# A change to a kernel

A Trainium2 kernel in Tile. Each change is traced through the code before it is run; then its result is given, and at the end why.

## The inputs

From the reference program:

~~~python
D_MODEL = 1024
BATCH = 1
SEQ = 128
DEPTH = 1
DEC_BATCH = 1
DEC_SEQ = 512
PAST_LEN = 128
GRID_W = 64
H_A = 8
DK = 64
DV = 64
W_A = H_A * DV
W_B = 512
CONV_W = 3
CHUNK = 64
D_FF = ((8 * D_MODEL // 3 + 255) // 256) * 256
N_IN = 3 * H_A * DK + W_A + 2 * H_A + 2 * H_A + 3 * W_B + 2 * D_MODEL
SPLITS = tuple(np.cumsum([3 * H_A * DK, W_A, 2 * H_A, 2 * H_A, 3 * W_B]).tolist())
EPS = 1e-6
kernel_name = "hybrid_deltanet_shortconv_diffusion_step"
_drawn_inputs = setup_inputs
def setup_inputs(seed: int = 0) -> dict:
    key = jax.random.key(seed)
    ks = jax.random.split(key, 20)
    nrm = lambda k, shape, s: jax.random.normal(k, shape, jnp.float32) * s
    dt = jnp.exp(jax.random.uniform(ks[10], (DEPTH, 2, H_A), jnp.float32,
                                    np.log(1e-3), np.log(1e-1)))
    return {
        "x_prompt": nrm(ks[0], (BATCH, SEQ, D_MODEL), 1.0),
        "x_sample": nrm(ks[1], (DEC_BATCH, DEC_SEQ, D_MODEL), 1.0),
        "state_delta": nrm(ks[2], (DEC_BATCH, DEPTH, 2, H_A, DK, DV), 0.05),
        "c": nrm(ks[3], (DEC_BATCH, D_MODEL), 1.0),
        "c_ctx": nrm(ks[4], (D_MODEL,), 1.0),
        "w_mod": nrm(ks[5], (DEPTH, D_MODEL, 6 * D_MODEL), 0.5 * D_MODEL ** -0.5),
        "b_mod": nrm(ks[6], (DEPTH, 6 * D_MODEL), 0.02),
        "norm_gains": 1.0 + nrm(ks[7], (DEPTH, 4, D_MODEL), 0.02),
        "w_in": nrm(ks[8], (DEPTH, D_MODEL, N_IN), D_MODEL ** -0.5),
        "conv_qkv": nrm(ks[9], (DEPTH, CONV_W, 3 * H_A * DK), CONV_W ** -0.5),
        "a_log": jnp.log(jax.random.uniform(ks[11], (DEPTH, 2, H_A), jnp.float32, 1.0, 16.0)),
        "dt_bias": dt + jnp.log(-jnp.expm1(-dt)),
        "onorm": 1.0 + nrm(ks[12], (DEPTH, DV), 0.02),
        "conv_sc": nrm(ks[13], (DEPTH, CONV_W, W_B), CONV_W ** -0.5),
        "w_branch_a": nrm(ks[14], (DEPTH, W_A, D_MODEL), W_A ** -0.5),
        "w_branch_b": nrm(ks[15], (DEPTH, W_B, D_MODEL), W_B ** -0.5),
        "w_out": nrm(ks[16], (DEPTH, D_MODEL, D_MODEL), D_MODEL ** -0.5),
        "w_ffn_in": nrm(ks[17], (DEPTH, D_MODEL, 2 * D_FF), D_MODEL ** -0.5),
        "w_ffn_out": nrm(ks[18], (DEPTH, D_FF, D_MODEL), D_FF ** -0.5),
    }
def setup_inputs(seed=0):
    import zlib
    import numpy as np
    out = dict(_drawn_inputs(seed))
    spreads = {}
    factors = {'state_delta': 8.0, 'onorm': 8.0}
    for name, (base, spread) in spreads.items():
        noise = np.random.default_rng([zlib.crc32(name.encode()), seed]).standard_normal(out[name].shape)
        drawn = base * np.exp(spread * noise) if base else spread * noise
        out[name] = __import__('jax').numpy.asarray(drawn.astype(out[name].dtype))
    for name, factor in factors.items():
        out[name] = (out[name] * factor).astype(out[name].dtype)
    return out
~~~

## The kernel

This version passes the check below. Parts that the changes do not touch are left out, as marked.

~~~python
# ... lines 1 to 4 stand in the diff
import concourse.tile as tile
from concourse import mybir
F32 = mybir.dt.float32
F32R = mybir.dt.float32r
I32 = mybir.dt.int32
AF = mybir.ActivationFunctionType
ALU = mybir.AluOpType
AX = mybir.AxisListType
PSUM = bass.MemoryType.PSUM
DRAM = bass.MemoryType.DRAM
P = 128
D = 1024
KT = D // P
CTX = 128
LAT = 512
TOK = CTX + LAT
NT = TOK // P
HALF = TOK // 2
# ... lines 23 to 26 left out
DFF = 2816
FT = DFF // P
EPS = 1e-6
NEG = -1.0e30
NIN_T = 45
class Kernel:
    def __init__(self, ctx, tc, ins, outs, dbg=None):
        self.tc, self.nc, self.ctx = tc, tc.nc, ctx
        self.I, self.O = ins, outs
        self.dbg = dbg or (lambda name, ap: None)
    def split(self, raw, shape, tag, pool=None, bufs=None):
        nc = self.nc
        pool = pool or self.wpool
        kw = {} if bufs is None else {"bufs": bufs}
        hi = pool.tile(shape, F32R, name=tag + "h", tag=tag + "h", **kw)
        lo = pool.tile(shape, F32R, name=tag + "l", tag=tag + "l", **kw)
        n = shape[1] // 2
        for s in (slice(0, n), slice(n, 2 * n)):
            nc.scalar.copy(out=hi[:, s], in_=raw[:, s])
            nc.vector.tensor_tensor(out=lo[:, s], in0=raw[:, s], in1=hi[:, s].bitcast(F32), op=ALU.subtract)
        return hi, lo
    def load_w(self, src, shape):
        raw = self.wpool.tile(shape, F32, name="wr", tag="wr")
        self.nc.sync.dma_start(out=raw, in_=src)
        return self.split(raw, shape, "w")
    def rsqrt(self, out, x, pool, n, tag):
        nc = self.nc
        xh = pool.tile([P, n], F32, name=tag + "xh", tag=tag + "xh")
        t = pool.tile([P, n], F32, name=tag + "t", tag=tag + "t")
        nc.vector.tensor_scalar(out=xh, in0=x, scalar1=-0.5, scalar2=None, op0=ALU.mult)
        nc.vector.tensor_scalar(out=out.bitcast(I32), in0=x.bitcast(I32), scalar1=-0.5,
                                scalar2=1597463007.0, op0=ALU.mult, op1=ALU.add)
        for _ in range(3):
            nc.vector.tensor_tensor(out=t, in0=out, in1=out, op=ALU.mult)
            nc.vector.tensor_tensor(out=t, in0=t, in1=xh, op=ALU.mult)
            nc.vector.scalar_tensor_tensor(out=out, in0=t, scalar=1.5, in1=out,
                                           op0=ALU.add, op1=ALU.mult)
    def mm3(self, out, ah, al, bh, bl, start, stop):
        mm = self.nc.tensor.matmul
        mm(out, lhsT=ah, rhs=bh, start=start, stop=False)
        mm(out, lhsT=ah, rhs=bl, start=False, stop=False)
        mm(out, lhsT=al, rhs=bh, start=False, stop=stop)
    def gemm_cm(self, w, xT, half, kt=KT):
        ps = self.psd.tile([P, 512], F32, name="d", tag="d")[:, 0:HALF]
        sl = slice(half * HALF, (half + 1) * HALF)
        for k in range(kt):
            self.mm3(ps, w[0][:, k, :], w[1][:, k, :], xT[0][:, k, sl], xT[1][:, k, sl],
                     k == 0, k == kt - 1)
        return ps
    def constants(self):
# ... lines 77 to 81 left out
        ident = c.tile([P, P], F32, name="ident")
        nc.gpsimd.affine_select(out=ident, in_=ones, pattern=[[-1, P]], compare_op=ALU.is_equal,
                                fill=0.0, base=0, channel_multiplier=1)
        self.ident = ident
# ... lines 86 to 111 left out
    def cond(self):
        nc = self.nc
        cv = self.cst.tile([P, KT, 2], F32, name="cv")
        nc.sync.dma_start(out=cv, in_=self.I["c2"])
        th = self.cst.tile([P, KT, 2], F32, name="cth")
        nc.scalar.activation(out=th, in_=cv, func=AF.Tanh, scale=0.5)
        nc.vector.tensor_scalar(out=th, in0=th, scalar1=0.5, scalar2=0.5, op0=ALU.mult, op1=ALU.add)
        nc.vector.tensor_tensor(out=cv, in0=cv, in1=th, op=ALU.mult)
        cs = self.cst.tile([P, KT, 4], F32R, name="cs")
# ... lines 121 to 162 stand in the diff
                                            in1=self.gains[:, gain, :].unsqueeze(2).broadcast_to([P, KT, 2]),
                                            op0=ALU.add, op1=ALU.mult)
        return s
    def rstd(self, xs, pool, tag, eps=EPS, scale=1.0 / D):
        nc = self.nc
        acc = pool.tile([P, len(xs)], F32, name=tag + "acc", tag=tag + "acc", bufs=2)
        for i, x in enumerate(xs):
            junk = pool.tile([P, x.shape[-1]], F32, name=tag + "junk", tag=tag + "junk", bufs=1)
            nc.scalar.activation(out=junk, in_=x, func=AF.Square, accum_out=acc[:, i:i + 1])
        v = pool.tile([P, 1], F32, name=tag + "v", tag=tag + "v", bufs=2)
        if len(xs) == 2:
            nc.vector.tensor_tensor(out=v, in0=acc[:, 0:1], in1=acc[:, 1:2], op=ALU.add)
            nc.vector.tensor_scalar(out=v, in0=v, scalar1=scale, scalar2=eps, op0=ALU.mult, op1=ALU.add)
        else:
            nc.vector.tensor_scalar(out=v, in0=acc, scalar1=scale, scalar2=eps, op0=ALU.mult, op1=ALU.add)
# ... lines 178 to 202 stand in the diff
        pw = self.psw.tile([P, 1024], F32, name="w", tag="w")
        for t in range(NT):
            nc.tensor.transpose(pw[:, t * P:(t + 1) * P], rows[:, t * P:(t + 1) * P], self.ident)
        par = c.tile([P, 2, 16], F32, name="par")
# ... lines 207 to 213 stand in the diff
                                in1=pv[:, :, 0:16], op=ALU.add)
        nc.vector.tensor_scalar(out=x[:, :, 16:32], in0=pv[:, :, 16:32], scalar1=-1.0, scalar2=None, op0=ALU.mult)
        nc.vector.scalar_tensor_tensor(out=u, in0=x, scalar=-1.0, in1=x, op0=ALU.mult, op1=ALU.max)
        nc.scalar.activation(out=u, in_=u, func=AF.Exp, scale=-1.0)
        nc.vector.tensor_scalar(out=w1, in0=u, scalar1=1.0, scalar2=None, op0=ALU.add)
# ... lines 219 to 232 left out
        pg = self.psw.tile([P, 1024], F32, name="w", tag="w")
# ... lines 234 to 257 left out
        egl = c.tile([P, 2, NT, H], F32, name="egl")
        for c2 in range(2):
# ... lines 260 to 266 stand in the diff
            nc.tensor.matmul(pr[32:40, s], lhsT=g[:, 1, t, :], rhs=self.tri[:, 1, :], start=True, stop=True)
            nc.tensor.matmul(pr[64:72, s], lhsT=g[:, 1, t, :], rhs=self.tri[:, 1, :], start=True, stop=False)
            nc.tensor.matmul(pr[64:72, s], lhsT=lnb[:, 1, t, :], rhs=self.ident, start=False, stop=True)
        scr = self.dram.tile([3, 2, H, NT, 64], F32, name="scr")
# ... lines 271 to 279 left out
    def conv(self, src, taps, i, y, off, nrow, ctx):
# ... lines 281 to 288 left out
        if ctx:
            nc.vector.scalar_tensor_tensor(out=y[:, 64:65], in0=src[:, 63:64], scalar=taps[:, 0, i:i + 1],
                                           in1=y[:, 64:65], op0=ALU.mult, op1=ALU.add)
            nc.vector.scalar_tensor_tensor(out=y[:, 63:64], in0=src[:, 64:65], scalar=taps[:, 2, i:i + 1],
                                           in1=y[:, 63:64], op0=ALU.mult, op1=ALU.add)
    def qkv(self, p, hT):
        nc = self.nc
        out = []
# ... lines 297 to 303 stand in the diff
                nc.scalar.activation(out=y[:, o:o + HALF], in_=ps, func=AF.Copy, scale=self.taps[:, 1, i:i + 1])
                self.conv(ps, self.taps, i, y, o, 5, h == 0)
            th = self.ab.tile([P, TOK], F32, name="th", tag="dt", bufs=2)
            nc.scalar.activation(out=th, in_=y, func=AF.Tanh, scale=0.5)
            nc.vector.scalar_tensor_tensor(out=y, in0=th, scalar=1.0, in1=y, op0=ALU.add, op1=ALU.mult)
# ... lines 309 to 315 stand in the diff
        T5 = lambda a: a.rearrange("p (t h x) -> p t h x", t=NT, h=2)
# ... lines 317 to 326 left out
        for j in range(2):
            sq = dn.tile([P, TOK], F32, name="sq", tag="t25")
# ... lines 329 to 338 left out
        for n_, (a, r) in enumerate((("eGB", rk), ("eT", rk), ("eG", rq))):
            for d in range(2):
                nc.vector.tensor_tensor(out=fac[:, n_, d], in0=g[a][:, d, :, h2], in1=r, op=ALU.mult)
        for d in range(2):
            nc.vector.tensor_scalar(out=fac[:, 3, d], in0=g["beta"][:, d, :, h2], scalar1=0.5, scalar2=None, op0=ALU.mult)
        qh = dn.tile([P, TOK], F32, name="qh", tag="t25")
# ... lines 345 to 353 stand in the diff
            nc.vector.tensor_tensor(out=qt[:, :, :, d, :], in0=T5(q), in1=bc(fac[:, 2, d], 64), op=ALU.mult)
            nc.vector.tensor_tensor(out=kl[:, d], in0=T5(k), in1=bc(fac[:, 1, d], 64), op=ALU.mult)
            nc.vector.tensor_tensor(out=bv[:, d], in0=T5(v), in1=bc(fac[:, 3, d], 64), op=ALU.mult)
        kqT = dn.tile([P, 2, TOK], F32, name="kqT", tag="kb")
        for j, x in enumerate((kh, qh)):
            pw = self.psw.tile([P, 1024], F32, name="w", tag="w")
# ... lines 360 to 373 stand in the diff
                                  in_=g["scr"][i, c2, h2].rearrange("h t x -> (h t x)").unsqueeze(0).broadcast_to([64, TOK]))
        pc = lambda a, d: bc(g[a][:, d, :, h2].rearrange("p t h -> p h t"), 64)
        sub = lambda o, a, b: nc.vector.tensor_tensor(out=o, in0=a, in1=b, op=ALU.subtract)
# ... lines 377 to 410 left out
        Md, E = self.Md, self.E
# ... lines 412 to 417 left out
        B = dn.tile([P, 32, 32], F32, name="blk", tag="kb")
        X = dn.tile([P, 32, 32], F32, name="X", tag="qx")
        tmp = dn.tile([P, 256], F32, name="otmp")
# ... lines 421 to 438 left out
        for c2 in range(2):
            s0 = slice(c2 * 64, c2 * 64 + 32)
            s1 = slice(c2 * 64 + 32, c2 * 64 + 64)
# ... lines 442 to 447 left out
        for c2 in range(2):
            s0 = slice(c2 * 64, c2 * 64 + 32)
            s1 = slice(c2 * 64 + 32, c2 * 64 + 64)
# ... lines 451 to 455 left out
            nc.scalar.activation(out=Ev[s0, 0, :, 32:64], in_=pw[s0, 0:320].rearrange("p (m x) -> p m x", x=32),
                                 func=AF.Copy, scale=-1.0)
            nc.vector.tensor_scalar(out=Ev[s1, 1, :, 0:32], in0=pw[s1, 0:320].rearrange("p (m x) -> p m x", x=32),
                                    scalar1=-1.0, scalar2=None, op0=ALU.mult)
# ... lines 460 to 466 stand in the diff
        bc = lambda a, n: a.unsqueeze(len(a.shape)).broadcast_to(list(a.shape) + [n])
        wT = dn.tile([P, 2, NT, 2, 64], F32, name="wT")
        for c2 in range(2):
            s = slice(c2 * 64, c2 * 64 + 64)
# ... lines 471 to 480 left out
        for part in range(2):
# ... lines 482 to 495 left out
        st = self.I["state"]
# ... lines 497 to 500 left out
        for s_ in range(8):
            ns = 2 if s_ < 2 else 1
            hf = s_ % 2
            ps = self.pss.tile([P, 512], F32, name="s", tag="s")
# ... lines 505 to 519 left out
            xs = [x for x in range(ns) if not (x == 0 and s_ == 7)]
# ... lines 521 to 549 left out
        sq = dn.tile([P, TOK], F32, name="sq", tag="o25")
# ... lines 551 to 564 left out
    def zgate(self, p, hT):
        nc = self.nc
        w = self.load_w(self.I["w_in"][13 + p], [P, KT, P])
        for h in range(2):
            s = slice(h * HALF, (h + 1) * HALF)
            ps = self.gemm_cm(w, hT, h)
            th = self.ab.tile([P, HALF], F32, name="zt", tag="dt", bufs=2)
            nc.scalar.activation(out=th, in_=ps, func=AF.Tanh, scale=0.5)
            nc.vector.scalar_tensor_tensor(out=self.zf[:, p, s], in0=th, scalar=1.0, in1=ps, op0=ALU.add, op1=ALU.mult)
    def short(self, i, hT):
        nc = self.nc
        ab = self.ab
        wc = self.load_w(self.I["w_in"][17 + 3 * i], [P, KT, P])
        cx = ab.tile([P, TOK], F32, name="cx", tag="dt", bufs=2)
        y = ab.tile([P, TOK], F32, name="cy", tag="dt", bufs=2)
        for h in range(2):
            ps = self.gemm_cm(wc, hT, h)
            nc.scalar.copy(out=cx[:, h * HALF:(h + 1) * HALF], in_=ps)
        wx = self.load_w(self.I["w_in"][18 + 3 * i], [P, KT, P])
        for h in range(2):
            s = slice(h * HALF, (h + 1) * HALF)
            ps = self.gemm_cm(wx, hT, h)
            nc.vector.tensor_tensor(out=cx[:, s], in0=cx[:, s], in1=ps, op=ALU.mult)
        nc.scalar.activation(out=y, in_=cx, func=AF.Copy, scale=self.tapsc[:, 1, i:i + 1])
        self.conv(cx, self.tapsc, i, y, 0, 10, True)
        wb = self.load_w(self.I["w_in"][19 + 3 * i], [P, KT, P])
        for h in range(2):
            s = slice(h * HALF, (h + 1) * HALF)
# ... lines 593 to 655 stand in the diff
                x = self.qkv(p, hT)
                with first():
                    pre[p] = self.prepare(p, x)
# ... lines 659 to 673 stand in the diff
            self.zgate(3, hT)
# ... lines 675 to 786 stand in the diff
    r["x_prompt"] = f("x_prompt").reshape(CTX, D)
    r["x_sample"] = f("x_sample").reshape(LAT, D)
    r["state"] = f("state_delta").reshape(2, H, DK, DK)
    c2 = np.stack([f("c_ctx").reshape(D), f("c").reshape(D)], axis=-1)
# ... lines 791 to 799 left out
    tiles = [ba]
# ... lines 801 to 808 left out
    r["w_in"] = np.stack([tl(t) for t in tiles])
    r["conv_qkv"] = f("conv_qkv").reshape(3, 12, P).transpose(2, 0, 1)
    r["conv_sc"] = f("conv_sc").reshape(3, 4, P).transpose(2, 0, 1)
    r["a_log"] = f("a_log").reshape(1, 16)
    r["dt_bias"] = f("dt_bias").reshape(1, 16)
    on = f("onorm").reshape(DK)
# ... lines 815 to 827 stand in the diff
    r["sel"] = sel
    return {k: np.ascontiguousarray(v) for k, v in r.items()}
_OUTS = {"y_prompt": (CTX, D), "y_sample": (LAT, D), "state": (2, H, DK, DK)}
def build(nc, arrays, dbg=None):
    ins = {n: nc.dram_tensor(f"in_{n}_dram", a.shape, mybir.dt.from_np(a.dtype), kind="ExternalInput").ap()
           for n, a in arrays.items()}
    outs = {n: nc.dram_tensor(f"out_{n}_dram", s, F32, kind="ExternalOutput").ap() for n, s in _OUTS.items()}
# ... lines 835 to 845 left out
~~~

## The check

Each version is built for the chip and then run in the instruction-level simulator with its race detector on. The run must end, and the outputs must be finite and agree with the reference within bounds. A version can fail by a data race, a semaphore race, a deadlock, NaN or inf, wrong values, a read of memory that it has not written, or a refusal by the build. The simulator fills memory that was never written with NaN and refuses most reads of bytes that still belong to an earlier tile. Tile gives a tile its slot at its first write; tiles of one tag take their slots in the order in which the code first writes them, while other ready work may be reordered; a deadlock over slots is found when the kernel is built.

## Change 1, to the kernel above

~~~diff
--- before.py
+++ after.py
@@ -1,4 +1,4 @@
-import math
+import itertools
 from contextlib import ExitStack
 import numpy as np
 import concourse.bass as bass
@@ -121,42 +121,41 @@
         nc.scalar.copy(out=cs[:, :, 0:2], in_=cv)
         nc.vector.tensor_tensor(out=cs[:, :, 2:4], in0=cv, in1=cs[:, :, 0:2].bitcast(F32), op=ALU.subtract)
         self.cs = cs
-    def mod_rows(self, blk):
-        nc = self.nc
-        ps = [self.psd.tile([P, 512], F32, name="d", tag="d") for _ in range(2)]
+    def mod_job(self, blk, alloc, finish, load=None):
+        nc = self.nc
+        ps = [alloc(), alloc()]
         for k in range(KT):
-            w = self.load_w(self.I["w_mod"][blk, k], [P, D])
+            w = (load or self.load_w)(self.I["w_mod"][blk, k], [P, D])
             for h in range(2):
                 for i in range(2):
                     nc.tensor.matmul(ps[h][0:4, :], lhsT=self.cs[:, k, :], rhs=w[i][:, h * 512:(h + 1) * 512],
                                      start=(k == 0 and i == 0), stop=(k == KT - 1 and i == 1))
+            if k < KT - 1:
+                yield
         for h in range(2):
-            row = self.cst.tile([5, 512], F32, name="mrow", tag="mrow", bufs=1)
+            row = self.cst.tile([5, 512], F32, name="mrow", tag="mrow", bufs=2)
             nc.sync.dma_start(out=row[4:5, :], in_=self.I["b_mod"][blk, :, h * 512:(h + 1) * 512])
             nc.scalar.copy(out=row[0:4, :], in_=ps[h][0:4, :])
-            yield h, row
-    def mod_cm(self, blk, name):
-        nc = self.nc
-        out = self.cst.tile([P, KT, 2], F32, name=name)
-        for h, row in self.mod_rows(blk):
+            finish(h, row)
+        yield
+    def cm_finish(self, out):
+        nc = self.nc
+        def f(h, row):
             ps = self.psd.tile([P, 512], F32, name="d", tag="d")
             for k in range(4):
                 nc.tensor.matmul(ps[:, 2 * k:2 * k + 2], lhsT=row[:, k * P:(k + 1) * P], rhs=self.selb[:, :, 0],
                                  start=True, stop=True)
             nc.scalar.copy(out=out[:, 4 * h:4 * h + 4, :], in_=ps[:, 0:8].rearrange("p (k v) -> p k v", v=2))
-        return out
-    def mod_tm(self, blk, gain, name):
-        nc = self.nc
-        out = self.gtp.tile([P, 2, D], F32, name=name, tag="gt")
-        g = self.gtp.tile([P, D], F32, name="grow", tag="grow")
-        nc.sync.dma_start(out=g, in_=self.I["gains_row"][gain:gain + 1].broadcast_to([P, D]))
-        for h, row in self.mod_rows(blk):
+        return f
+    def tm_finish(self, out, g):
+        nc = self.nc
+        def f(h, row):
             s = slice(h * 512, (h + 1) * 512)
             for v in range(2):
                 ps = self.psd.tile([P, 512], F32, name="d", tag="d")
                 nc.tensor.matmul(ps, lhsT=self.selb[:, v, :], rhs=row, start=True, stop=True)
                 nc.vector.tensor_tensor(out=out[:, v, s], in0=g[:, s], in1=ps, op=ALU.mult)
-        return out
+        return f
     def scale_of(self, sc, gain, name):
         s = self.cst.tile([P, KT, 2], F32, name=name)
         self.nc.vector.scalar_tensor_tensor(out=s, in0=sc, scalar=1.0,
@@ -178,25 +177,11 @@
         r = pool.tile([P, 1], F32, name=tag + "r", tag=tag + "r", bufs=2)
         self.rsqrt(r, v, pool, 1, tag)
         return r
-    def norm_T(self, xn, scale, shift, hT, alloc, tmp):
-        nc = self.nc
-        for k in range(KT):
-            f = tmp.tile([P, TOK], F32, name="hf", tag="hf", bufs=2)
-            for v, tiles in ((0, range(0, 1)), (1, range(1, NT))):
-                ps = alloc()
-                n = len(tiles) * P
-                for i, t in enumerate(tiles):
-                    nc.tensor.transpose(ps[:, i * P:(i + 1) * P], xn[t][:, k * P:(k + 1) * P], self.ident)
-                o = 0 if v == 0 else CTX
-                nc.scalar.activation(out=f[:, o:o + n], in_=ps[:, 0:n], func=AF.Identity,
-                                     scale=scale[:, k, v:v + 1], bias=shift[:, k, v:v + 1])
-            nc.vector.tensor_copy(out=hT[0][:, k, :], in_=f)
-            nc.vector.tensor_tensor(out=hT[1][:, k, :], in0=f, in1=hT[0][:, k, :].bitcast(F32), op=ALU.subtract)
     def gates(self, hT):
         nc = self.nc
         c = self.gat
         w = self.load_w(self.I["w_in"][0], [P, KT, P])
-        rows = self.dn.tile([P, TOK], F32, name="barows", tag="t25")
+        rows = self.da.tile([P, TOK], F32, name="barows", tag="t25")
         for h in range(2):
             ps = self.gemm_cm(w, hT, h)
             nc.scalar.copy(out=rows[:, h * HALF:(h + 1) * HALF], in_=ps)
@@ -207,7 +192,7 @@
         nc.sync.dma_start(out=par[:, 0, :], in_=self.I["dt_bias"].broadcast_to([P, 16]))
         nc.sync.dma_start(out=par[:, 1, :], in_=self.I["a_log"].broadcast_to([P, 16]))
         nc.scalar.activation(out=par[:, 1, :], in_=par[:, 1, :], func=AF.Exp)
-        gtmp = self.dn.tile([P, 4, NT, 32], F32, name="gtmp", tag="t25")
+        gtmp = self.da.tile([P, 4, NT, 32], F32, name="gtmp", tag="t25")
         x, u, w1, l = (gtmp[:, i] for i in range(4))
         pv = pw[:, 0:TOK].rearrange("p (t x) -> p t x", x=P)
         nc.vector.tensor_tensor(out=x[:, :, 0:16], in0=par[:, 0, :].unsqueeze(1).broadcast_to([P, NT, 16]),
@@ -260,7 +245,7 @@
             nc.scalar.activation(out=egl[:, c2].rearrange("p t h -> p (t h)"), in_=pl[:, c2 * 512:c2 * 512 + n],
                                  func=AF.Exp)
         pr = self.psw.tile([P, 1024], F32, name="w", tag="w")
-        rsb = self.dn.tile([P, TOK], F32, name="rsb", tag="t25")
+        rsb = self.da.tile([P, TOK], F32, name="rsb", tag="t25")
         for t in range(NT):
             s = slice(t * P, (t + 1) * P)
             nc.tensor.matmul(pr[0:8, s], lhsT=g[:, 0, t, :], rhs=self.tri[:, 0, :], start=True, stop=True)
@@ -297,7 +282,7 @@
         for j in range(3):
             w = self.load_w(self.I["w_in"][1 + 3 * p + j], [P, KT, P])
             i = 4 * j + p
-            y = self.ab.tile([P, TOK], F32, name="cm", tag="cm", bufs=4)
+            y = self.da.tile([P, TOK], F32, name="cm", tag="cm", bufs=4)
             for h in range(2):
                 ps = self.gemm_cm(w, hT, h)
                 o = h * HALF
@@ -309,7 +294,7 @@
             out.append(y)
         return out
     def prepare(self, p, qkv):
-        nc, dn, g = self.nc, self.dn, self.g
+        nc, dn, dc, g = self.nc, self.da, self.dc, self.g
         mm = nc.tensor.matmul
         h2 = slice(2 * p, 2 * p + 2)
         bc = lambda a, n: a.unsqueeze(len(a.shape)).broadcast_to(list(a.shape) + [n])
@@ -345,9 +330,9 @@
         kh = dn.tile([P, TOK], F32, name="kh", tag="t25")
         nc.vector.tensor_tensor(out=T5(kh), in0=T5(k), in1=bc(rk, 64), op=ALU.mult)
         nc.vector.tensor_tensor(out=T5(qh), in0=T5(q), in1=bc(rq, 64), op=ALU.mult)
-        kt = dn.tile([P, 2, NT, 2, 64], F32, name="kt")
-        kl = dn.tile([P, 2, NT, 2, 64], F32, name="kl", bufs=2)
-        bv = dn.tile([P, 2, NT, 2, 64], F32, name="bv")
+        kt = dc.tile([P, 2, NT, 2, 64], F32, name="kt")
+        kl = dc.tile([P, 2, NT, 2, 64], F32, name="kl", bufs=2)
+        bv = dc.tile([P, 2, NT, 2, 64], F32, name="bv")
         qt = dn.tile([P, NT, 2, 2, 64], F32, name="qt", tag="qx")
         for d in range(2):
             nc.vector.tensor_tensor(out=kt[:, d], in0=T5(k), in1=bc(fac[:, 0, d], 64), op=ALU.mult)
@@ -360,14 +345,14 @@
             for t in range(NT):
                 nc.tensor.transpose(pw[:, t * P:(t + 1) * P], x[:, t * P:(t + 1) * P], self.ident)
             nc.scalar.copy(out=kqT[:, j, :], in_=pw[:, 0:TOK])
-        qtT = dn.tile([P, 2, NT, P], F32, name="qtT", bufs=2)
+        qtT = dc.tile([P, 2, NT, P], F32, name="qtT", bufs=2)
         for hd in range(2):
             pw = self.psw.tile([P, 1024], F32, name="w", tag="w")
             for t in range(NT):
                 nc.tensor.transpose(pw[:, t * P:(t + 1) * P], qt[:, t, hd].rearrange("p d x -> p (d x)"), self.ident)
             nc.scalar.copy(out=qtT[:, hd].rearrange("p t x -> p (t x)"), in_=pw[:, 0:TOK])
         em = dn.tile([P, 2, 2, NT, 64], F32, name="em")
-        ea = dn.tile([P, 2, 2, NT, 64], F32, name="ea", bufs=2)
+        ea = dc.tile([P, 2, 2, NT, 64], F32, name="ea", bufs=2)
         for c2 in range(2):
             for t_, d, i in ((em, 0, 0), (em, 1, 2), (ea, 0, 0), (ea, 1, 1)):
                 nc.sync.dma_start(out=t_[c2 * 64:c2 * 64 + 64, d].rearrange("p h t x -> p (h t x)"),
@@ -460,7 +445,7 @@
         self.dbg(f"E{p}", E)
         return dict(kt=kt, kl=kl, bv=bv, qtT=qtT, ea=ea)
     def scan(self, p, pre):
-        nc, dn, g, E = self.nc, self.dn, self.g, self.E
+        nc, dn, g, E = self.nc, self.dc, self.g, self.E
         kt, kl, bv, qtT, ea = (pre[n] for n in ("kt", "kl", "bv", "qtT", "ea"))
         mm = nc.tensor.matmul
         h2 = slice(2 * p, 2 * p + 2)
@@ -593,63 +578,89 @@
             ps = self.gemm_cm(wb, hT, h)
             nc.vector.tensor_tensor(out=y[:, s], in0=y[:, s], in1=ps, op=ALU.mult)
         nc.sync.dma_start(out=self.ybd[i], in_=y)
+    def gate_th(self, i, hT):
+        nc = self.nc
+        w = self.load_w(self.I["w_in"][29 + i], [P, KT, P])
+        t = self.ab.tile([P, TOK], F32, name="gt", tag="dt", bufs=2)
+        for h in range(2):
+            ps = self.gemm_cm(w, hT, h)
+            nc.scalar.activation(out=t[:, h * HALF:(h + 1) * HALF], in_=ps, func=AF.Tanh, scale=0.5)
+        nc.sync.dma_start(out=self.thd[i], in_=t)
     def run(self):
-        nc, tc, ctx, I, O = self.nc, self.tc, self.ctx, self.I, self.O
+        nc, tc, I, O = self.nc, self.tc, self.I, self.O
         pool = lambda st, name, bufs=1, **kw: st.enter_context(
             tc.tile_pool(name=name, bufs=bufs, **({} if kw.get("space") == DRAM else {"reuse_waits": "tile"}), **kw))
+        stack = lambda *a, **kw: (lambda st: (st, pool(st, *a, **kw)))(ExitStack())
+        ctx = self.ctx
         self.cst = pool(ctx, "cst")
-        self.wpool = pool(ctx, "wp", 2)
         self.dram = pool(ctx, "dram", 1, space=DRAM)
         self.psd = pool(ctx, "psd", 3, space=PSUM)
-        hst = ExitStack()
-        hp = pool(hst, "hp", side="right")
-        newhT = lambda: [hp.tile([P, KT, TOK], F32R, name=f"hT{i}", tag=f"hT{i}") for i in range(2)]
-        hT = newhT()
-        self.constants()
-        self.cond()
-        xrow = lambda t: I["x_prompt"] if t == 0 else I["x_sample"][(t - 1) * P:t * P]
-        x1d = self.dram.tile([NT, P, D], F32, name="x1d")
-        mid = ExitStack()
-        self.ab = pool(mid, "ab", side="right")
+        wst, self.wpool = stack("wp", 2)
+        abst, self.ab = stack("ab", side="right")
+        hst, hp = stack("hp", side="right")
+        hT = [hp.tile([P, KT, TOK], F32R, name=f"hT{i}") for i in range(2)]
         self.zf = self.ab.tile([P, 4, TOK], F32, name="zf")
         self.ybd = self.dram.tile([4, P, TOK], F32, name="ybd")
+        self.thd = self.dram.tile([16, P, TOK], F32, name="thd")
+        x1d = self.dram.tile([NT, P, D], F32, name="x1d")
+        xrow = lambda t: I["x_prompt"] if t == 0 else I["x_sample"][(t - 1) * P:t * P]
+        cm = {n: self.cst.tile([P, KT, 2], F32, name=n) for n in ("sh1", "sc1", "sh2", "sc2")}
         with ExitStack() as st:
             xp = pool(st, "xp")
-            psn = pool(st, "psn", 4, space=PSUM)
-            xn = []
+            psn = pool(st, "psn", 3, space=PSUM)
+            psm = pool(st, "psm", 2, space=PSUM)
+            self.cond()
+            xs = []
             for t in range(NT):
                 x = xp.tile([P, D], F32, name=f"x{t}")
                 nc.sync.dma_start(out=x, in_=xrow(t))
-                r = self.rstd([x], xp, "n1")
-                nc.vector.tensor_scalar(out=x, in0=x, scalar1=r, scalar2=None, op0=ALU.mult)
-                xn.append(x)
-            sh1 = self.mod_cm(0, "sh1")
-            sc1 = self.mod_cm(1, "sc1")
-            s1 = self.scale_of(sc1, 0, "s1")
-            self.dbg("sh1", sh1)
-            self.norm_T(xn, s1, sh1, hT, lambda: psn.tile([P, 512], F32, name="n", tag="n"), xp)
+                xs.append(x)
+            self.constants()
+            def load(src, shape):
+                raw = xp.tile(shape, F32, name="mr", tag="mr", bufs=5)
+                nc.sync.dma_start(out=raw, in_=src)
+                return self.split(raw, shape, "w")
+            for blk, n in enumerate(("sh1", "sc1")):
+                for _ in self.mod_job(blk, lambda: psm.tile([P, 512], F32, name="m", tag="m"), self.cm_finish(cm[n]), load):
+                    pass
+            s1 = self.scale_of(cm["sc1"], 0, "s1")
+            xT = xp.tile([P, KT, TOK], F32, name="xT")
+            with tc.high_priority(offset=100000):
+                for t in range(NT):
+                    r = self.rstd([xs[t]], xp, "n1")
+                    nc.vector.tensor_scalar(out=xs[t], in0=xs[t], scalar1=r, scalar2=None, op0=ALU.mult)
+                    for g in range(2):
+                        ps = psn.tile([P, 512], F32, name="n", tag="n")
+                        for i in range(4):
+                            k = 4 * g + i
+                            nc.tensor.transpose(ps[:, i * P:(i + 1) * P], xs[t][:, k * P:(k + 1) * P], self.ident)
+                        nc.scalar.copy(out=xT[:, 4 * g:4 * g + 4, t * P:(t + 1) * P],
+                                       in_=ps.rearrange("p (k x) -> p k x", x=P))
+            for k in range(KT):
+                for v, s in ((0, slice(0, CTX)), (1, slice(CTX, TOK))):
+                    nc.vector.tensor_scalar(out=xT[:, k, s], in0=xT[:, k, s], scalar1=s1[:, k, v:v + 1],
+                                            scalar2=cm["sh1"][:, k, v:v + 1], op0=ALU.mult, op1=ALU.add)
+                nc.scalar.copy(out=hT[0][:, k, :], in_=xT[:, k, :])
+                nc.vector.tensor_tensor(out=hT[1][:, k, :], in0=xT[:, k, :], in1=hT[0][:, k, :].bitcast(F32), op=ALU.subtract)
         self.dbg("hT", hT[0].bitcast(F32))
         with ExitStack() as st:
             self.gat = pool(st, "gat")
-            self.dn = pool(st, "dn")
+            class Tags:
+                def __init__(s, p, n):
+                    s.p, s.n = p, n
+                def tile(s, shape, dt, name=None, tag=None, bufs=None):
+                    tag = tag or name
+                    return s.p.tile(shape, dt, name=name, tag=tag, bufs=bufs or s.n.get(tag, 1))
+            da = pool(st, "da")
+            self.da = Tags(da, {"t25": 5})
+            self.dc = Tags(pool(st, "dc", side="right"), {"o25": 2})
             self.psw = pool(st, "psw", 1, space=PSUM)
             self.psv = pool(st, "psv", 1, space=PSUM)
             self.pss = pool(st, "pss", 1, space=PSUM)
-            self.dnbufs = 7
-            orig = self.dn
-            class Ring:
-                def tile(s, shape, dt, name=None, tag=None, bufs=None, **kw):
-                    if tag in ("t25", "o25"):
-                        bufs = {"t25": 5, "o25": 2}[tag]
-                    if tag is None:
-                        tag = name
-                    return orig.tile(shape, dt, name=name, tag=tag, bufs=bufs or 1, **kw)
-            self.dn = Ring()
-            self.E = orig.tile([P, 2, 2, NT, 64], F32, name="E")
+            self.E = self.dc.tile([P, 2, 2, NT, 64], F32, name="E")
             nc.gpsimd.memset(self.E, 0.0)
-            self.Md = orig.tile([P, 32, 32], F32, name="Md")
+            self.Md = da.tile([P, 32, 32], F32, name="Md")
             nc.gpsimd.memset(self.Md, 0.0)
-            self.gates(hT)
             first = lambda: tc.high_priority(offset=100000)
             pre = {}
             def prep(p):
@@ -659,15 +670,16 @@
             def scan(p):
                 with first():
                     self.scan(p, pre[p])
+            self.gates(hT)
             prep(0)
             self.zgate(0, hT)
             scan(0)
             prep(1)
             self.zgate(1, hT)
+            self.short(0, hT)
             scan(1)
             prep(2)
             self.zgate(2, hT)
-            self.short(0, hT)
             self.short(1, hT)
             scan(2)
             prep(3)
@@ -675,112 +687,186 @@
             scan(3)
             self.short(2, hT)
             self.short(3, hT)
-        with ExitStack() as st:
-            self.gtp = pool(st, "gt1")
-            gt1 = self.mod_tm(2, 1, "gt1")
-            sh2 = self.mod_cm(3, "sh2")
-            sc2 = self.mod_cm(4, "sc2")
-            s2 = self.scale_of(sc2, 2, "s2")
-            psa = pool(st, "psa", 5, space=PSUM)
-            mp = pool(st, "mp")
-            mh = mp.tile([P, KT, TOK], F32R, name="mh")
-            ml = mp.tile([P, KT, TOK], F32R, name="ml")
-            bst = ExitStack()
-            bp = pool(bst, "bp", side="right")
-            self.dbg("ya", self.zf)
-            ya = self.split(self.zf, [P, 4, TOK], "ya", bp)
-            ybr = bp.tile([P, 4, TOK], F32, name="ybr")
-            nc.sync.dma_start(out=ybr, in_=self.ybd.rearrange("i p t -> p i t"))
-            yb = self.split(ybr, [P, 4, TOK], "yb", bp)
-            for j in range(KT):
-                wa = self.load_w(I["w_in"][29 + 2 * j], [P, KT, P])
-                th = []
-                for n in range(2):
-                    w = wa if n == 0 else self.load_w(I["w_in"][30 + 2 * j], [P, KT, P])
-                    t_ = bp.tile([P, TOK], F32, name="bth", tag="bth", bufs=2)
-                    for h in range(2):
-                        ps = self.gemm_cm(w, hT, h)
-                        nc.scalar.activation(out=t_[:, h * HALF:(h + 1) * HALF], in_=ps, func=AF.Tanh, scale=0.5)
-                    th.append(t_)
-                wb = self.load_w(I["w_br"][j], [P, 8, P])
-                m = bp.tile([P, TOK], F32, name="bm", tag="bm", bufs=1)
+            for i in range(16):
+                self.gate_th(i, hT)
+        hst.close()
+        gst, gp = stack("gp")
+        mst, mp = stack("mp")
+        bst, bp = stack("bp", side="right")
+        gt1 = gp.tile([P, 2, D], F32, name="gt1")
+        grow = gp.tile([P, D], F32, name="grow")
+        nc.sync.dma_start(out=grow, in_=I["gains_row"][1:2].broadcast_to([P, D]))
+        pmst, psm = stack("psm", 2, space=PSUM)
+        ma = lambda: psm.tile([P, 512], F32, name="m", tag="m")
+        fill = itertools.chain(self.mod_job(2, ma, self.tm_finish(gt1, grow)), self.mod_job(3, ma, self.cm_finish(cm["sh2"])),
+                               self.mod_job(4, ma, self.cm_finish(cm["sc2"])))
+        mh = mp.tile([P, KT, TOK], F32R, name="mh")
+        ml = mp.tile([P, KT, TOK], F32R, name="ml")
+        ybr = bp.tile([P, 4, TOK], F32, name="ybr")
+        nc.sync.dma_start(out=ybr, in_=self.ybd.rearrange("i p t -> p i t"))
+        yb = self.split(ybr, [P, 4, TOK], "yb", bp, 1)
+        ya = self.split(self.zf, [P, 4, TOK], "ya", bp, 1)
+        for j in range(KT):
+            wb = self.load_w(I["w_br"][j], [P, 8, P])
+            th = []
+            for n in range(2):
+                t_ = bp.tile([P, TOK], F32, name="bth", tag="bth", bufs=4)
+                nc.sync.dma_start(out=t_, in_=self.thd[2 * j + n])
+                th.append(t_)
+            for n, y in ((1, yb), (0, ya)):
                 for h in range(2):
                     s = slice(h * HALF, (h + 1) * HALF)
-                    for n, y in enumerate((ya, yb)):
-                        ps = self.gemm_cm([w_[:, 4 * n:4 * n + 4, :] for w_ in wb], y, h, 4)
-                        t_ = th[n]
-                        nc.vector.scalar_tensor_tensor(out=t_[:, s], in0=t_[:, s], scalar=1.0, in1=ps, op0=ALU.add, op1=ALU.mult)
-                nc.vector.tensor_tensor(out=m, in0=th[0], in1=th[1], op=ALU.add)
-                nc.scalar.copy(out=mh[:, j, :], in_=m)
-                nc.vector.tensor_tensor(out=ml[:, j, :], in0=m, in1=mh[:, j, :].bitcast(F32), op=ALU.subtract)
-            bst.close()
-            mid.close()
-            bp = pool(st, "bp2", side="right")
-            yt = [bp.tile([P, D], F32, name=f"yt{t}") for t in range(NT)]
-            for hf in range(2):
-                acc = [psa.tile([P, 512], F32, name="acc", tag="acc") for _ in range(NT)]
-                for k in range(KT):
-                    w = self.load_w(I["w_out"][hf, k], [P, 512])
-                    for t in range(NT):
-                        s = slice(t * P, (t + 1) * P)
-                        self.mm3(acc[t], mh[:, k, s], ml[:, k, s], w[0], w[1], k == 0, k == KT - 1)
+                    ps = self.gemm_cm([w_[:, 4 * n:4 * n + 4, :] for w_ in wb], y, h, 4)
+                    nc.vector.scalar_tensor_tensor(out=th[n][:, s], in0=th[n][:, s], scalar=1.0, in1=ps,
+                                                   op0=ALU.add, op1=ALU.mult)
+            m = th[1]
+            nc.vector.tensor_tensor(out=m, in0=th[0], in1=th[1], op=ALU.add)
+            nc.scalar.copy(out=mh[:, j, :], in_=m)
+            nc.vector.tensor_tensor(out=ml[:, j, :], in0=m, in1=mh[:, j, :].bitcast(F32), op=ALU.subtract)
+            for _ in range(3):
+                next(fill, None)
+        s2 = self.scale_of(cm["sc2"], 2, "s2")
+        pmst.close()
+        bst.close()
+        abst.close()
+        h2st, hp = stack("hp2", side="right")
+        h2 = [hp.tile([P, KT, TOK], F32R, name=f"h2T{i}") for i in range(2)]
+        bst, bp = stack("bp2", side="right")
+        past, psa = stack("psa", 5, space=PSUM)
+        yt = [bp.tile([P, D], F32, name=f"yt{t}") for t in range(NT)]
+        def load_o(src):
+            raw = self.wpool.tile([P, 2, 512], F32, name="wr", tag="wr")
+            nc.sync.dma_start(out=raw, in_=src)
+            return self.split(raw, [P, 2, 512], "wo", bp, 4)
+        acc = [psa.tile([P, 512], F32, name="acc", tag="acc") for _ in range(NT)]
+        for kk in range(4):
+            w = load_o(I["w_out"][0, kk])
+            for i in range(2):
+                k = 2 * kk + i
                 for t in range(NT):
-                    nc.scalar.copy(out=yt[t][:, hf * 512:(hf + 1) * 512], in_=acc[t])
-            for t in range(NT):
+                    s = slice(t * P, (t + 1) * P)
+                    self.mm3(acc[t], mh[:, k, s], ml[:, k, s], w[0][:, i], w[1][:, i], k == 0, k == KT - 1)
+        for t in range(NT):
+            nc.scalar.copy(out=yt[t][:, 0:512], in_=acc[t])
+        ws = [load_o(I["w_out"][1, kk]) for kk in range(4)]
+        for t in range(NT):
+            s = slice(t * P, (t + 1) * P)
+            v = min(t, 1)
+            acc = psa.tile([P, 512], F32, name="acc", tag="acc")
+            for k in range(KT):
+                w = ws[k // 2]
+                self.mm3(acc, mh[:, k, s], ml[:, k, s], w[0][:, k % 2], w[1][:, k % 2], k == 0, k == KT - 1)
+            with tc.high_priority(offset=100000):
+                nc.scalar.copy(out=yt[t][:, 512:1024], in_=acc)
                 r = self.rstd([yt[t]], bp, "n2", eps=4 * EPS)
                 xx = bp.tile([P, D], F32, name="xx", tag="xx", bufs=2)
                 nc.sync.dma_start(out=xx, in_=xrow(t))
-                nc.vector.scalar_tensor_tensor(out=yt[t], in0=yt[t], scalar=r, in1=gt1[:, min(t, 1), :], op0=ALU.mult, op1=ALU.mult)
+                nc.vector.scalar_tensor_tensor(out=yt[t], in0=yt[t], scalar=r, in1=gt1[:, v, :], op0=ALU.mult, op1=ALU.mult)
                 nc.vector.tensor_tensor(out=yt[t], in0=yt[t], in1=xx, op=ALU.add)
                 nc.sync.dma_start(out=x1d[t], in_=yt[t])
                 r = self.rstd([yt[t]], bp, "n3")
                 nc.vector.tensor_scalar(out=yt[t], in0=yt[t], scalar1=r, scalar2=None, op0=ALU.mult)
-            h2 = newhT()
-            self.norm_T(yt, s2, sh2, h2, lambda: psa.tile([P, 512], F32, name="acc", tag="acc"), bp)
-        with ExitStack() as st:
-            fp = pool(st, "fp")
-            psa = pool(st, "psa2", 5, space=PSUM)
-            ah = fp.tile([P, FT, TOK], F32R, name="ah")
-            al = fp.tile([P, FT, TOK], F32R, name="al")
-            for j in range(FT):
-                wg = self.load_w(I["w_ffn_in"][2 * j], [P, KT, P])
-                wu = self.load_w(I["w_ffn_in"][2 * j + 1], [P, KT, P])
-                for h in range(2):
-                    s = slice(h * HALF, (h + 1) * HALF)
-                    pg = self.gemm_cm(wg, h2, h)
-                    pu = self.gemm_cm(wu, h2, h)
-                    a = fp.tile([P, HALF], F32, name="fa", tag="fa", bufs=2)
-                    nc.scalar.activation(out=a, in_=pg, func=AF.Silu)
-                    nc.vector.tensor_tensor(out=a, in0=a, in1=pu, op=ALU.mult)
-                    nc.scalar.copy(out=ah[:, j, s], in_=a)
-                    nc.vector.tensor_tensor(out=al[:, j, s], in0=a, in1=ah[:, j, s].bitcast(F32), op=ALU.subtract)
-            hst.close()
-            fq = pool(st, "fq", side="right")
-            self.gtp = fq
-            gt2 = self.mod_tm(5, 3, "gt2")
-            y0 = fq.tile([P, NT, 512], F32, name="y0")
-            for hf in range(2):
-                acc = [psa.tile([P, 512], F32, name="acc", tag="acc") for _ in range(NT)]
-                for k in range(FT):
-                    w = self.load_w(I["w_ffn_out"][hf, k], [P, 512])
-                    for t in range(NT):
-                        s = slice(t * P, (t + 1) * P)
-                        self.mm3(acc[t], ah[:, k, s], al[:, k, s], w[0], w[1], k == 0, k == FT - 1)
-                if hf == 0:
-                    for t in range(NT):
-                        nc.scalar.copy(out=y0[:, t, :], in_=acc[t])
+                f = bp.tile([P, KT, P], F32, name="hf", tag="hf", bufs=1)
+                for g in range(2):
+                    ps = psa.tile([P, 512], F32, name="acc", tag="acc")
+                    for i in range(4):
+                        k = 4 * g + i
+                        nc.tensor.transpose(ps[:, i * P:(i + 1) * P], yt[t][:, k * P:(k + 1) * P], self.ident)
+                    for i in range(4):
+                        k = 4 * g + i
+                        nc.scalar.activation(out=f[:, k, :], in_=ps[:, i * P:(i + 1) * P], func=AF.Identity,
+                                             scale=s2[:, k, v:v + 1], bias=cm["sh2"][:, k, v:v + 1])
+                nc.vector.tensor_copy(out=h2[0][:, :, s], in_=f)
+                nc.vector.tensor_tensor(out=h2[1][:, :, s], in0=f, in1=h2[0][:, :, s].bitcast(F32), op=ALU.subtract)
+        past.close()
+        bst.close()
+        mst.close()
+        gst.close()
+        wst.close()
+        wst, self.wpool = stack("wf", 4)
+        fst, fp = stack("fp")
+        past, psa = stack("psa2", 5, space=PSUM)
+        row2 = fp.tile([5, D], F32, name="row2")
+        fill = self.mod_job(5, lambda: psa.tile([P, 512], F32, name="acc", tag="acc"),
+                            lambda h, row: nc.scalar.copy(out=row2[:, h * 512:(h + 1) * 512], in_=row))
+        ah = [fp.tile([P, TOK], F32R, name=f"ah{j}") for j in range(FT)]
+        al = [fp.tile([P, TOK], F32R, name=f"al{j}") for j in range(FT)]
+        ws = {}
+        def ffn(j, h):
+            s = slice(h * HALF, (h + 1) * HALF)
+            if j not in ws:
+                ws[j] = [self.load_w(I["w_ffn_in"][2 * j + i], [P, KT, P]) for i in range(2)]
+            pg, pu = (self.gemm_cm(w, h2, h) for w in ws[j])
+            a = fp.tile([P, HALF], F32, name="fa", tag="fa", bufs=2)
+            nc.scalar.activation(out=a, in_=pg, func=AF.Silu)
+            nc.vector.tensor_tensor(out=a, in0=a, in1=pu, op=ALU.mult)
+            nc.scalar.copy(out=ah[j][:, s], in_=a)
+            nc.vector.tensor_tensor(out=al[j][:, s], in0=a, in1=ah[j][:, s].bitcast(F32), op=ALU.subtract)
+        for j, h in [(0, 0), (1, 0), (0, 1), (1, 1)] + [(j, h) for j in range(2, FT) for h in range(2)]:
+            ffn(j, h)
+            if j > 3 and h:
+                next(fill, None)
+        for _ in fill:
+            pass
+        h2st.close()
+        fq_st, fq = stack("fq", side="right")
+        gt2 = fq.tile([P, 2, D], F32, name="gt2")
+        grow = fq.tile([P, D], F32, name="grow2")
+        nc.sync.dma_start(out=grow, in_=I["gains_row"][3:4].broadcast_to([P, D]))
+        y0 = fq.tile([P, NT, 512], F32, name="y0")
+        sq = fq.tile([P, NT, 2], F32, name="sq4")
+        def load_f(src):
+            raw = self.wpool.tile([P, 2, 512], F32, name="wr", tag="wr", bufs=2)
+            nc.sync.dma_start(out=raw, in_=src)
+            return self.split(raw, [P, 2, 512], "w")
+        def part(acc, w, kk, t):
+            s = slice(t * P, (t + 1) * P)
+            for i in range(2):
+                k = 2 * kk + i
+                self.mm3(acc, ah[k][:, s], al[k][:, s], w[0][:, i], w[1][:, i], k == 0, k == FT - 1)
+        TAIL = 4
+        NK = FT // 2
+        acc = [psa.tile([P, 512], F32, name="acc", tag="acc") for _ in range(NT)]
+        for kk in range(NK):
+            w = load_f(I["w_ffn_out"][0, kk])
             for t in range(NT):
-                r = self.rstd([y0[:, t, :], acc[t]], fq, "n4")
-                xx = fq.tile([P, D], F32, name="fx", tag="fx", bufs=1)
+                part(acc[t], w, kk, t)
+        for h in range(2):
+            self.tm_finish(gt2, grow)(h, row2[:, h * 512:(h + 1) * 512])
+        for t in range(NT):
+            junk = fq.tile([P, 512], F32, name="junk", tag="junk", bufs=1)
+            nc.scalar.activation(out=junk, in_=acc[t], func=AF.Square, accum_out=sq[:, t, 0:1])
+            nc.vector.tensor_tensor(out=y0[:, t, :], in0=gt2[:, min(t, 1), 0:512], in1=acc[t], op=ALU.mult)
+        acc = [psa.tile([P, 512], F32, name="acc", tag="acc") for _ in range(NT)]
+        for kk in range(NK - TAIL):
+            w = load_f(I["w_ffn_out"][1, kk])
+            for t in range(NT):
+                part(acc[t], w, kk, t)
+        ws = [load_f(I["w_ffn_out"][1, kk]) for kk in range(NK - TAIL, NK)]
+        for t in range(NT):
+            for i, w in enumerate(ws):
+                part(acc[t], w, NK - TAIL + i, t)
+            with tc.high_priority(offset=100000):
+                xx = fq.tile([P, D], F32, name="fx", tag="fx", bufs=2)
                 nc.sync.dma_start(out=xx, in_=x1d[t])
-                for hf in range(2):
-                    s = slice(hf * 512, (hf + 1) * 512)
-                    o = fq.tile([P, 512], F32, name="fo", tag="fo", bufs=2)
-                    nc.vector.scalar_tensor_tensor(out=o, in0=(y0[:, t, :] if hf == 0 else acc[t]), scalar=r,
-                                                   in1=gt2[:, min(t, 1), s], op0=ALU.mult, op1=ALU.mult)
-                    nc.vector.tensor_tensor(out=o, in0=o, in1=xx[:, s], op=ALU.add)
-                    dst = O["y_prompt"] if t == 0 else O["y_sample"][(t - 1) * P:t * P]
-                    nc.sync.dma_start(out=dst[:, s], in_=o)
+                junk = fq.tile([P, 512], F32, name="junk", tag="junk", bufs=1)
+                nc.scalar.activation(out=junk, in_=acc[t], func=AF.Square, accum_out=sq[:, t, 1:2])
+                v = fq.tile([P, 1], F32, name="v4", tag="v4", bufs=2)
+                r = fq.tile([P, 1], F32, name="r4", tag="r4", bufs=2)
+                nc.vector.tensor_tensor(out=v, in0=sq[:, t, 0:1], in1=sq[:, t, 1:2], op=ALU.add)
+                nc.vector.tensor_scalar(out=v, in0=v, scalar1=1.0 / D, scalar2=EPS, op0=ALU.mult, op1=ALU.add)
+                self.rsqrt(r, v, fq, 1, "n4")
+                dst = O["y_prompt"] if t == 0 else O["y_sample"][(t - 1) * P:t * P]
+                nc.vector.scalar_tensor_tensor(out=xx[:, 0:512], in0=y0[:, t, :], scalar=r, in1=xx[:, 0:512],
+                                               op0=ALU.mult, op1=ALU.add)
+                nc.sync.dma_start(out=dst[:, 0:512], in_=xx[:, 0:512])
+                o = fq.tile([P, 512], F32, name="fo", tag="fo", bufs=2)
+                nc.vector.scalar_tensor_tensor(out=o, in0=acc[t], scalar=r, in1=gt2[:, min(t, 1), 512:1024],
+                                               op0=ALU.mult, op1=ALU.mult)
+                nc.vector.tensor_tensor(out=xx[:, 512:1024], in0=xx[:, 512:1024], in1=o, op=ALU.add)
+                nc.sync.dma_start(out=dst[:, 512:1024], in_=xx[:, 512:1024])
+        for st in (fq_st, past, fst, wst):
+            st.close()
 def layout(inp):
     f = lambda n: np.asarray(inp[n])
     r = {}
@@ -815,13 +901,13 @@
     r["onorm"] = np.concatenate([on, on]).reshape(P, 1)
     wa, wb = f("w_branch_a").reshape(W, D), f("w_branch_b").reshape(W, D)
     r["w_br"] = np.stack([np.concatenate([tl(x[:, j * P:(j + 1) * P]) for x in (wa, wb)], axis=1) for j in range(KT)])
-    r["w_out"] = f("w_out").reshape(KT, P, 2, 512).transpose(2, 0, 1, 3)
+    r["w_out"] = f("w_out").reshape(KT // 2, 2, P, 2, 512).transpose(3, 0, 2, 1, 4)
     wf = f("w_ffn_in").reshape(D, 2 * DFF)
     t = []
     for j in range(FT):
         t += [tl(wf[:, j * P:(j + 1) * P]), tl(wf[:, DFF + j * P:DFF + (j + 1) * P])]
     r["w_ffn_in"] = np.stack(t)
-    r["w_ffn_out"] = f("w_ffn_out").reshape(FT, P, 2, 512).transpose(2, 0, 1, 3)
+    r["w_ffn_out"] = f("w_ffn_out").reshape(FT // 2, 2, P, 2, 512).transpose(3, 0, 2, 1, 4)
     sel = np.zeros((5, 2, P), np.float32)
     for v in range(2):
         sel[[v, 2 + v, 4], v] = 1.0
~~~

### Trace

1. Hunks in order.
- Import: `math` leaves, `itertools` arrives.
- `mod_rows`/`mod_cm`/`mod_tm` become the generator `mod_job` with `cm_finish` and `tm_finish`; tag `mrow` goes from 1 slot to 2.
- `norm_T` goes.
- `gates`, `qkv`, `prepare` and `scan` take tiles from `da` and `dc`; `cm` leaves `ab`.
- New `gate_th` stores tanh rows to DRAM `thd`.
- `run`: new pools and order; phase one gets `psn` 3 and `psm` 2; `gp`, `mp`, `bp`, `hp2`, `bp2`, `psa` follow; the FFN gets `wf` with 4 buffers, `fp` with 22 `ah`, 22 `al` and `row2`; the output part gets `fq`.
- `layout`: `w_out` and `w_ffn_out` are regrouped in K pairs.

2. Does anything still use `math`? The printed lines do not. Lines left out could, and nothing printed settles it.

3. `mod_job` by hand. `ps = [alloc(), alloc()]`; k=0 starts with `start=(k == 0 and i == 0)`, i=1 adds, k=7, i=1 stops. It yields after k=0..6, then the k=7 resumption also runs both `finish` calls and yields, so 8 yields per job. Each of the two accumulators has its own bank, so one group's start does not clear the other's bits, as the Trainium skill's PSUM page describes zero regions. In phase one both jobs are drained by `for _ in ...: pass`. `row` partitions 0 to 3 come from PSUM and partition 4 from the bias DMA, so all five are written before `rhs` or `lhsT` reads them.

4. Is the mixing-phase fill finished before its results are read? Three jobs of 8 yields are 24; `for _ in range(3)` over 8 values of j is 24 `next` calls. The 24th call resumes job 4 at k=7 and runs both finishes before yielding. `s2 = self.scale_of(cm["sc2"], ...)` therefore comes after the last write of `sc2`.

5. PSUM banks. Phase one: `psd` 3 + `psn` 3 + `psm` 2 = 8. Mixing: 3 + 2. `pmst.close()` precedes `psa` with 5, giving 8. `psa2` also gives 8. In the FFN, `mod_job(5)` holds two `psa2` slots until its finish, and the 18 `next` calls finish it before five `acc` tiles are taken. Nothing is over.

6. Layout. `reshape(KT // 2, 2, P, 2, 512).transpose(3, 0, 2, 1, 4)` gives [half, kk, P, i, 512]. `I["w_out"][0, kk]` is [P, 2, 512], and K block 2*kk+i is `w[0][:, i]`. `split` of [P,2,512] has n=1, slices 0:1 and 1:2. FT=22 gives kk 0..10; the last is k=21, equal to `FT - 1`. The tail runs kk 7..10 after 0..6. These agree.

7. Slots for held weights. In the second `w_out` half, `ws` keeps four pairs in `wo` with bufs 4, and the first half's readers precede in code, so the slots become free. In the FFN, trips (0,0), (1,0), (0,1), (1,1) hold four split weights against four slots of `wh`/`wl`. The tail holds four against four. No cycle appears from these counts.

8. `gate_th` stores i=0..15 from `w_in[29 + i]`; the mixer reads `thd[2 * j + n]`, j=0..7, the same rows that the old `29 + 2 * j` and `30 + 2 * j` used. All are written before the first read. `m = th[1]` with `in1=th[1]` is an in-place add at identical addresses. `psd` work here reads `hT` before `hst.close()`.

9. Can the pools coexist in SBUF? Bytes per partition, mixing: `wp` 2×3×4096 = 24576, `gp` 12288, `mp` 40960, `ab` 10240+5120 = 15360, `bp` 10240+20480+20480+10240 = 61440, total 154624 plus `cst`. The `w_out` part: 24576 + 12288 + 40960 + `hp2` 40960 + `bp2` (yt 20480, wo 32768, xx 8192, two junks 8192, hf 4096) 73728 = 192512, plus small tiles and `cst`. Both have room.

10. FFN, in bytes. `wst, self.wpool = stack("wf", 4)`; `load_w` gives no `bufs`, so `wr`, and through `split` `wh` and `wl`, take the pool's 4: 12 × 4096 = 49152. `ah` and `al`: 44 × 640×4 = 44 × 2560 = 112640. `row2` 1024×4 = 4096. `fa` 2 × 1280 = 2560. `h2T0` and `h2T1`: 2 × 8×640×4 = 40960. `h2st.close()` comes only after all `ffn` calls, so these are alive together. The sum is 49152 + 112640 + 4096 + 2560 + 40960 = 209408.

11. What `cst` adds: `mrow` 2 × 2048 = 4096 makes 213504. Printed small tiles: `ident` 512, `cv` 64, `cth` 64, `cs` 128, four `cm` 256, `s1` and `s2` 128, together 1152, makes 214656. Constants in omitted lines (`tri`, `selb`, `gains`, `taps`) can only add. The Trainium skill's SBUF page gives 224 KiB less 16 KiB of descriptor scratch, about 208 KiB = 212992. The printed tiles alone exceed it by 1664 bytes.

12. Does something lessen the sum? `load_f` asks `tag="wr", bufs=2`, but the earlier `load_w` calls in the same pool ask for 4 of that tag. If the 2 governed the whole tag, `wr` would shrink by 8192 and the total would be 206464 plus the unseen constants, which fits. The printed code gives no sign that a later call shrinks a tag already used at 4, and two different counts for one tag could itself be rejected. `ab`, `gp`, `mp`, `wp` are already closed and not in the sum. The previous FFN used `wp` 24576 + 112640 + 2560 + 40960 = 180736, so the growth is 24576 from `wf` and 4096 from `row2`.

13. Remaining places. `fq` after `h2st.close()`: 8192 + 4096 + 10240 + 2048 + 8192 + 4096 plus small tiles, about 36.9 KB, is less than the freed 40960, so that phase is slightly below the FFN peak, though still near the limit. `y0` now holds `gt2` times `acc`, and the last step multiplies only by `r` and adds `xx`; the algebra agrees. `sq[:, t, 0:1]` and `1:2` are both written before the add. Each VectorE operation there has one PSUM input. `tm_finish` reads `row2` after the drained fill.

14. Weighing: the arithmetic, the accumulation groups and the slot counts trace cleanly. The one fault is space: the FFN pools need over 208 KiB on any schedule, met at build time. The uncertainty is how the builder treats the mixed `bufs` of `wr` and its exact limit. The forecast is a refusal for lack of SBUF.

Verdict before the run: the build refuses it (chance of passing: 27 in 100).

### Result

The version was refused by the build.

~~~text
AssertionError: In a pool, same tags must have the same bufs, align_bytes and offset, but bufs 2 != 4 or align_bytes 32 != 32 or offset None != None for wr
  line 928, in kernel: build(nc, arrays)
  line 922, in build: Kernel(ctx, tc, ins, outs, dbg).run()
  line 831, in run: w = load_f(I["w_ffn_out"][0, kk])
  line 819, in load_f: raw = self.wpool.tile([P, 2, 512], F32, name="wr", tag="wr", bufs=2)
~~~

## Trying a fix

Step 12 raised this fault. The 2 is the explicit `bufs=2` of `wr` in `load_f`; the 4 is the default of pool `wf`, taken by `load_w`. Asking for 2 in `load_w` gives both calls one count and avoids the space that 4 would cost.

~~~diff
--- before.py
+++ after.py
@@ -47,5 +47,5 @@
         return hi, lo
     def load_w(self, src, shape):
-        raw = self.wpool.tile(shape, F32, name="wr", tag="wr")
+        raw = self.wpool.tile(shape, F32, name="wr", tag="wr", bufs=2)
         self.nc.sync.dma_start(out=raw, in_=src)
         return self.split(raw, shape, "w")
~~~

Pool `wp` already defaults to 2, so only `wf` changes: `wr` has 2 slots, while `wh` and `wl` keep 4. A raw tile is free once `split` has read it, so held weights do not need more. The printed FFN sum falls from 214656 to 206464 bytes, below 212992 before the unseen constants. Those constants, and faults in later lines that the refused build never reached, are the remaining risk. Chance of passing: 72 in 100.

The patched version passed the check.

The run confirms that with `wr` at 2 on both sides the build goes through and every output agrees; it was not run on a chip. The patch cures the fault and adds no wait beyond slot reuse. It gives up two of the four raw weight buffers that `wf` offered `load_w`, while `wh` and `wl` keep 4. That 4 would have overflowed SBUF was not tested.

## Why change 1 failed

Within a pool, one tag must keep one `bufs`, whether the count is written out or taken from the pool's default. The rule comes from the builder's own assertion, which asks the same of `align_bytes` and `offset`. Before the change, every printed request for `wr` went to the pool `wp` and named no count, so all of them resolved to its default of 2.

On a chip. The build refuses this version, so no program exists and nothing reaches a chip.

The trace in hindsight. The refusal was forecast by a wrong cause: space. Step 12 touched the real one, "two different counts for one tag could itself be rejected", but left it as a doubt.

Step 14 is false: "The one fault is space".

Step 13 is false: "Each VectorE operation there has one PSUM input". The add of `sq[:, t, 0:1]` and `sq[:, t, 1:2]` has none.

The sums recount: 209408, then 213504, then 214656, which is 1664 over 212992. The build stopped before any space message, so no run shows whether that total is refused. The patched version has `wr` at 2, 8192 bytes less, and fits.

The first result settles that a later `bufs=2` does not shrink the tag. Step 2 left the use of `math` open; the patched version passes without the import.

To carry over. When a change gives a pool a new default `bufs` or adds an explicit one, list every `tile` call that reaches that pool under each tag, helpers included, and compare the counts they resolve to before adding up space.
